# A change to a kernel

A Trainium2 kernel in raw Bass. Each change is traced through the code before it is run; then its result is given, and at the end why.

## The inputs

From the reference program:

~~~python
D_MODEL = 1024
BATCH = 1
SEQ = 512
DEPTH = 1
N_META = 16
HEAD_DIM = 64
SWA_Q_HEADS = D_MODEL // (2 * HEAD_DIM)
SWA_KV_HEADS = max(SWA_Q_HEADS // 4, 1)
SWA_GROUP = SWA_Q_HEADS // SWA_KV_HEADS
FOX_HEADS = D_MODEL // (2 * HEAD_DIM)
SWA_Q_W = SWA_Q_HEADS * HEAD_DIM
SWA_KV_W = SWA_KV_HEADS * HEAD_DIM
FOX_W = FOX_HEADS * HEAD_DIM
D_MIX = SWA_Q_W + FOX_W
OFF_QA = SWA_Q_W
OFF_KA = OFF_QA + SWA_KV_W
OFF_VA = OFF_KA + SWA_KV_W
OFF_QB = OFF_VA + FOX_W
OFF_KB = OFF_QB + FOX_W
OFF_VB = OFF_KB + FOX_W
D_PROJ = OFF_VB + FOX_HEADS
WINDOW = 128
BLOCK = 128
N_BUCKETS = 32
MAX_DISTANCE = 128
D_FF = -(-8 * D_MODEL // (3 * 256)) * 256
EPS = 1e-6
NEG_INF = -1e30
CHUNK = 64
A_HEADS = 8
A_DK = 128
A_DV = 128
A_QK = A_HEADS * A_DK
A_V = A_HEADS * A_DV
CONV_W = 4
CONV_CH = 2 * A_QK + A_V
B_HEADS = 8
B_DK = 128
B_DV = 128
B_K = B_HEADS * B_DK
B_V = B_HEADS * B_DV
IN_SPLITS = (A_QK, A_QK, A_V, A_HEADS, A_HEADS, A_V, B_K, B_V, B_K, B_V, D_MODEL, D_MODEL)
def setup_inputs(seed=0):
    out = dict(first_inputs(seed))
    for name, value in second_inputs(seed + 1).items():
        if name != "x":
            out[name + "_2"] = value
    return out
def setup_inputs(seed=0):
    import zlib
    import numpy as np
    out = dict(_drawn_inputs(seed))
    spreads = {}
    factors = {'sinks': 8.0,
     'norm1_2': 4.811,
     'a_onorm_2': 19.729,
     'b_lower_bound_2': 31.036,
     'b_onorm_2': 64.0,
     'norm2_2': 30.224,
     'final_norm_2': 8.08}
    for name, (base, spread) in spreads.items():
        noise = np.random.default_rng([zlib.crc32(name.encode()), seed]).standard_normal(out[name].shape)
        drawn = base * np.exp(spread * noise) if base else spread * noise
        out[name] = jnp.asarray(drawn.astype(out[name].dtype))
    for name, factor in factors.items():
        out[name] = (out[name] * factor).astype(out[name].dtype)
    return out
~~~

## The kernel

This version passes the check below. Parts that the changes do not touch are left out, as marked.

~~~python
from contextlib import ExitStack
import numpy as np
import concourse.bass as bass
from concourse import mybir
F32 = mybir.dt.float32
F32R = mybir.dt.float32r
I32 = mybir.dt.int32
U32 = mybir.dt.uint32
ALU = mybir.AluOpType
ACT = mybir.ActivationFunctionType
AX = mybir.AxisListType.X
P = 128
# ... lines 13 to 18 left out
TT = SEQ // P
HD = 64
H = 8
# ... lines 22 to 26 left out
FT = DFF // P
EPS = 1e-6
NEG = -1e30
C = P
# ... lines 31 to 36 stand in the diff
TOPK = 16
NKEYS = 128
NEXP = NKEYS * NKEYS
PAIRS = PH * TOPK
# ... lines 41 to 45 left out
RING = 4
# ... lines 47 to 57 left out
for _name, _n in STREAM:
    TILE[_name] = _at
    _at += {"in1": DENSE_IN + 3 + MIXED_IN, "gate_up": 0, "down": DT, "b_i": 8 // PAIR}.get(_name, _n)
FIRST_OF = {}
_at = 0
for _name, _n in STREAM:
    FIRST_OF[_name] = _at
    _at += _n
# ... lines 66 to 72 stand in the diff
CONST_W = _at
TOE_W = 2 * WIN + WIN - 1
TOE_M = L + META - 1
TOE = 1024
PARAM = {}
_at = 0
for _name, _w in [("ln_pre_mix", DT), ("ln_post_mix", DT), ("ln_pre_ffn", DT), ("ln_post_ffn", DT),
# ... lines 80 to 82 left out
    PARAM[_name] = (_at, _at + _w)
    _at += _w
PARAM_W = _at
def build(nc, xT, weights, params, beta_alpha_w, consts, toeplitz, sinks, keys, final_norm, experts, out):
    with ExitStack() as ctx:
# ... lines 88 to 91 left out
        low_rest = nc.dram_tensor("low_rest", [P, DT, SEQ], F32, kind="Internal")
        h_rest = nc.dram_tensor("h_rest", [P, DT, SEQ], F32, kind="Internal")
        row_copy = nc.dram_tensor("decay_rows", [2, TT, H, P], F32, kind="Internal")
        scratch = nc.dram_tensor("toeplitz_rows", [H, TOE], F32, kind="Internal")
        ps = ctx.enter_context(nc.psum_tensor("ps", [P, 8, 512], F32))
# ... lines 97 to 117 left out
        QUERY_W = 4
# ... lines 119 to 128 left out
        gtmp = sb("gtmp", [P, 2, L])
        small = sb("small", [P, 64])
        def const(name):
            a, b = CONST[name]
            return con[:, a:b]
        def param(name):
            a, b = PARAM[name]
# ... lines 136 to 141 stand in the diff
        slot = DT * SEQ
        flat_h = h_all[:, :, :].rearrange("p k t -> p (k t)")
        def region(at, *shape):
            n = int(np.prod(shape))
            v = arena[:, at:at + n] if at < 8 * slot else flat_h[:, at - 8 * slot:at - 8 * slot + n]
            if len(shape) == 2:
                v = v.rearrange("p (a b) -> p a b", b=shape[1])
            if len(shape) == 3:
                v = v.rearrange("p (a b c) -> p a b c", b=shape[1], c=shape[2])
            return v
        B = [at * slot for at in range(9)]
        query_w = region(at_query_w, QUERY_W * DT, P).rearrange("p (c k) m -> p c k m", k=DT)
        at = 0
# ... lines 155 to 172 left out
        at = 8 * slot + 2 * (L + 2)
# ... lines 174 to 187 left out
        def blocks(n):
            return region(B[n], TT, H, P)
# ... lines 190 to 213 left out
        hi_ready = sem("hi_ready")
        w_ready = sem("w_ready")
# ... lines 216 to 255 left out
        conv_done = sem("conv_done")
        silu_done = sem("silu_done")
        s = {name: sem(name) for name in (
# ... lines 259 to 265 stand in the diff
            "dots", "gelu", "coef", "gates_set", "diag", "v_used", "y_ready", "y_act", "y_out", "stored")}
        uv_in = [sem(f"uv_in{i}") for i in range(UV)]
        uv_first = [sem(f"uv_first{i}") for i in range(8)]
        OFF_RING = FIRST_OF["pq"] + RING
# ... lines 270 to 279 left out
        ITEMS = [(tt, 0, pair) for pair in range(4) for tt in range(1, TT + 1)]
        ITEMS += [(tt, 1, pair) for tt in range(1, TT) for pair in range(2)]
        ITEMS += [(tt, 1, pair) for tt, pair in ((3, 2), (4, 0), (3, 3), (4, 1), (2, 2), (4, 2), (2, 3), (4, 3), (1, 2), (1, 3))]
        MIXED = [(0, 2), (0, 3), (1, 0), (1, 1), (1, 2), (1, 3)]
        MIXED_AT = [(n, j) for n in range(22) for j in range(2 if n < 16 or n % 3 == 0 else 3)]
        assert len(MIXED_AT) == MIXED_IN * DT
        MIXED_END = {MIXED_AT[DT * j + DT - 1]: j for j in range(MIXED_IN)}
        def mixed_before(kind, pair):
            return 1 + DENSE_IN + 3 + MIXED.index((kind, pair)) + 1 if (kind, pair) in MIXED else 0
        def item(n):
            tt, kind, pair = ITEMS[n]
            q0, qn = META + P * (tt - 1), P
            first = max(1, tt - 1) if kind == 0 else 1
            tiles = [(t, META + P * (t - 1)) for t in range(first, tt + 1)]
            keys = k1[:, 0] if kind == 0 else k1[:, 1 + pair]
            heads = slice(pair, pair + 5, 4) if kind == 0 else slice(2 * pair, 2 * pair + 2)
            return tt, kind, pair, q0, qn, tiles, P * len(tiles), q1[:, pair + 4 * kind, q0:q0 + qn], keys, heads
        FIRST = META + 3 * P
# ... lines 298 to 302 left out
        at = ROWS * 2 * D
# ... lines 304 to 347 left out
        def piece(p):
            n = max(0, p - 1)
            heads = slice(p, p + 1) if p < 2 else slice(0, 2)
            bank = (6, 5)[p] if p < 2 else 6 + n % 2
            return n // PARTS, n % PARTS, heads, range(2 * heads.start, 2 * heads.stop), bank
        LAST_PAIR = TT * PAIRS // 2 - 1
# ... lines 354 to 363 stand in the diff
        for u in range(len(HALVES_AFTER)):
            for n in range(sum(HALVES_AFTER[:u]), sum(HALVES_AFTER[:u + 1])):
                if n % 2:
# ... lines 367 to 376 left out
        def _(sp):
# ... lines 378 to 389 left out
            for n in range(RING + rounds * RING, CHUNKS):
                if OFF_RING <= n < OFF_RING + QUERY_W:
                    continue
                before = n - RING if n < OFF_RING or n >= OFF_RING + QUERY_W + RING else n - RING - QUERY_W
                sp.wait_ge(chunk_done, before + 1)
# ... lines 395 to 406 left out
        def _(pe):
            mm, tr = nc.tensor.matmul, nc.tensor.transpose
# ... lines 409 to 474 left out
            def sum_tile(src, k):
                count["sq"] += 1
                pe.wait_ge(sq_ready, count["sq"])
                width = src.shape[-1]
# ... lines 479 to 488 left out
            def last_sums(src):
# ... lines 490 to 494 left out
                mm(ps[:, 6, :], ones, src[:, DT - 1, :], start=False, stop=True).then_inc(sumsq_ready, 1)
# ... lines 496 to 537 left out
            flip = const("flip")
# ... lines 539 to 542 left out
            mm(ps[:, 4, :], flip, flat_m[:, P:5 * P], start=True, stop=True).then_inc(toe_ready, 1)
            meet(pe, 2)
            def scores(n):
                tt, kind, pair, q0, qn, tiles, real, q, keys, heads = item(n)
                p = n % 2
                if (kind, pair) in MIXED:
                    pe.wait_ge(evac, mixed_before(kind, pair))
# ... lines 550 to 556 left out
                for h in range(2):
                    for b, c0, k0, kn in spans:
                        out_ = ps[0:qn, b + h, c0:c0 + kn] if b < 6 else ps[0:qn, 6, P * h:P * h + P]
                        last = mm(out_, q, keys[:, h, k0:k0 + kn], start=True, stop=True)
                last.then_inc(scores_ready, 1)
            def turn(n):
                tt, kind, pair, q0, qn, tiles, real, q, keys, heads = item(n)
# ... lines 564 to 568 left out
                for h in range(2):
                    last = tr(ps[0:META, 4 + h, 3 * P:3 * P + qn], prob[0:qn, n % 3, h, 0:META], ident[0:qn, 0:qn])
                    for j in range(len(tiles)):
                        out_ = ps[:, 4 + h, j * P:(j + 1) * P] if j < 3 else ps[:, 7, (2 + h) * P:(3 + h) * P]
                        last = tr(out_, prob[:, n % 3, h, META + j * P:META + (j + 1) * P], ident)
                last.then_inc(probsT_ready, 1)
            def weigh(n):
                tt, kind, pair, q0, qn, tiles, real, q, keys, heads = item(n)
# ... lines 577 to 686 left out
            turned = 0
            def turn_group(source, bank, after=2):
                nonlocal turned
                if after and turned >= after:
                    pe.wait_ge(s["tr_taken"], turned - after + 1)
                for j in range(4):
                    last = tr(ps[:, bank, j * P:(j + 1) * P], source(j), ident)
                last.then_inc(s["tr_ready"], 1)
                turned += 1
            def by_token(T_):
                return lambda g, j: T_[:, 4 * (g % 2) + j, (g // 2) * P:(g // 2 + 1) * P]
            def beside(n):
# ... lines 699 to 706 left out
                if n in (21, 22):
                    pe.wait_ge(s["l2_rstd"], 4)
                    pe.wait_ge(silu_done, 20)
# ... lines 710 to 721 left out
            def turn_keys(g):
                turn_group(lambda j: by_token(KT)(g, j), g % 2)
            pe.wait_ge(s["l2_done"], 4)
            pe.wait_ge(s["tr_taken"], 2)
            pe.wait_ge(s["glast_taken"], 1)
            for g in range(2):
                products(g, KT, KK_BANKS, s["kk_taken"]).then_inc(s["kk_ready"], 1)
            pe.wait_ge(evac, TILE["a_q"] + 24)
            for g in range(2):
                pe.wait_ge(s["tr_taken"], 3 + g)
                products(g, QT, KQ_BANKS, s["kq_taken"]).then_inc(s["kq_ready"], 1)
                turn_keys(g)
            for g in range(2, 8):
                products(g, KT, KK_BANKS, s["kk_taken"]).then_inc(s["kk_ready"], 1)
                products(g, QT, KQ_BANKS, s["kq_taken"]).then_inc(s["kq_ready"], 1)
                turn_keys(g)
                if g < 4:
# ... lines 739 to 803 stand in the diff
                if g >= 2:
                    pe.wait_ge(s["uw_taken"], g - 1)
                if g >= 4:
                    pe.wait_ge(s["bc_taken"], g - 3)
                mm(ps[:, 4 + g % 4, :], sel[0:H, g, :], rowE[0:H, :], start=True, stop=True).then_inc(s["bc_ready"], 1)
                for j in range(4):
                    mm(ps[:, g % 2, j * P:(j + 1) * P], grp(XT, g, j), grp(VB, g, j), start=True, stop=True)
                    last = mm(ps[:, 2 + g % 2, j * P:(j + 1) * P], grp(KG, g, j), grp(XT, g, j), start=True, stop=True)
                last.then_inc(s["uw_ready"], 1)
            meet(pe, 9)
            QD, AT, WT, U = tokens(0), blocks(4), blocks(1), blocks(5)
            UPDATES = 2 * (NC - 1)
            def sum_chunk(done, c):
# ... lines 817 to 819 left out
                for g in range(2):
                    last = mm(ps[:, 6 + g, :], ones, normr[:, 4 * g:4 * g + 4, c * C:(c + 1) * C], start=True, stop=True)
                last.then_inc(s["l2_sum"], 1)
            normr = region(B[2], 8, SEQ)
# ... lines 824 to 945 left out
            def key_scores(p):
                t, part, heads, lists, bank = piece(p)
# ... lines 948 to 985 left out
            def residual(t):
                for half in range(2):
                    for j in range(3):
                        mm(ps[:, 2 * (t % 2) + half, j * P:(j + 1) * P], h_all[:, 4 * half + j, META + t * P:META + (t + 1) * P],
                           ident, start=False, stop=False)
            def residual_end(t):
                for half in range(2):
                    last = mm(ps[:, 2 * (t % 2) + half, 3 * P:4 * P], h_all[:, 4 * half + 3, META + t * P:META + (t + 1) * P],
                              ident, start=False, stop=True)
# ... lines 995 to 1020 left out
            for pair in range(PAIRS // 2):
# ... lines 1022 to 1031 left out
                for e in (2 * pair, 2 * pair + 1):
                    at, rows_ = buffer(e)
# ... lines 1034 to 1039 left out
            for n in range(PARTS, NPARTS):
# ... lines 1041 to 1046 left out
                for e in range(n * PART, n * PART + PART):
                    if e == n * PART + UV and n % PARTS == 1:
                        residual(t)
                    if e == TT * PAIRS - UV:
                        for half in range(2):
                            mm(ps[:, yb + half, 3 * P:4 * P], h_all[:, 4 * half + 3, META + t * P:META + (t + 1) * P],
                               ident, start=False, stop=False)
                    at, rows_ = buffer(e)
# ... lines 1055 to 1062 left out
        def _(act):
# ... lines 1064 to 1081 left out
            def tile():
                arrive()
                ahead()
# ... lines 1085 to 1101 left out
            def inverse_root(width, rstd=rstd):
# ... lines 1103 to 1108 left out
                fn(rstd[:, 0:width], rstd[:, 0:width], ACT.Exp, scale=-0.5).then_inc(rstd_ready, 1)
# ... lines 1110 to 1187 left out
            def exps(n):
                tt, kind, pair, q0, qn, tiles, real, q, keys, heads = item(n)
# ... lines 1190 to 1197 left out
            def take_turned(n):
                tt, kind, pair, q0, qn, tiles, real, q, keys, heads = item(n)
# ... lines 1200 to 1209 left out
            def take_mixed(n):
                tt, kind, pair, q0, qn, tiles, real, q, keys, heads = item(n)
# ... lines 1212 to 1214 left out
            def take_queries(n, j):
                if (n, j) not in MIXED_END:
                    return
                kind, pair = MIXED[MIXED_END[n, j]]
                count["chunk"] += 1
                act.wait_ge(chunk_done, count["chunk"])
                fn(q1[:, pair + 4 * kind, META:L], ps[:, 6, :], ACT.Copy, scale=HD ** -0.5).then_inc(evac, 1)
# ... lines 1222 to 1254 left out
            for j in range(2):
                act.wait_ge(gate_scaled, j + 1)
                fn(gtmp[:, j, META:L], gtmp[:, j, META:L], ACT.Silu).then_inc(gated, 1)
# ... lines 1258 to 1265 left out
            with act.Fori(0, FT // 2 - 1) as i:
                for j in range(2):
                    upper_ahead(i, 2 * j)
                    act.wait_ge(gate_scaled, i * 2 + (j + 3))
                    fn(gtmp[:, j, META:L], gtmp[:, j, META:L], ACT.Silu).then_inc(gated, 1)
# ... lines 1271 to 1295 left out
            DEC, VB, KG, KD = blocks(4), blocks(6), blocks(7), blocks(3)
# ... lines 1297 to 1307 left out
            def take_v(g, t, half, b):
                act.wait_ge(s["tr_ready"], g + 1)
# ... lines 1310 to 1312 left out
                last.then_inc(s["tr_taken"], 1)
            def beside(n):
# ... lines 1315 to 1348 left out
                if n in (4, 8, 12, 16):
                    act.wait_ge(silu_done, n)
# ... lines 1351 to 1356 left out
            def take_keys(g):
                act.wait_ge(s["tr_ready"], (4, 5, 6, 9, 12, 13, 14, 15)[g] + 1)
# ... lines 1359 to 1364 left out
                last.then_inc(s["tr_taken"], 1)
            act.wait_ge(h_moved, 16)
            for n in range(25):
# ... lines 1368 to 1380 left out
                if n >= 1:
                    act.wait_ge(conv_done, n)
                    fn(dst3[(n - 1) // 8][:, (n - 1) % 8, :], acc[:, (n - 1) % 2, :], ACT.Silu).then_inc(silu_done, 1)
# ... lines 1384 to 1392 left out
            for g in range(4, 8):
                take_keys(g)
            def quad(A, g):
# ... lines 1396 to 1427 stand in the diff
                act.wait_ge(s["uw_ready"], g + 1)
                fn(quad(U, g), bank(g % 2), ACT.Copy)
                fn(quad(WT, g), bank(2 + g % 2), ACT.Copy).then_inc(s["uw_taken"], 1)
# ... lines 1431 to 1436 left out
            def outputs(OT, done, roots, low):
                for c in range(NC):
                    cs = slice(c * C, (c + 1) * C)
# ... lines 1440 to 1456 left out
            def gates_of(name, func, full=None, hi=None, roots=None):
                for n in range(8 + (full is not None)):
# ... lines 1459 to 1471 left out
                    fn(gtmp[:, at % 2, 0:SEQ], ps[:, bank_of(name, n), :], func).then_inc(gated, 1)
# ... lines 1473 to 1495 left out
            def join_blocks(u):
                m, half = LEVELS[u // 2 - 1], u % 2
                for t in range(TT):
                    n = TT * u + t
                    act.wait_ge(s["lev_mm"], n + 1)
                    for j0 in range(0, P, 2 * m):
                        rows_, cols = slice(j0, j0 + m), slice(j0 + m, j0 + 2 * m)
# ... lines 1503 to 1506 left out
            for u in range(2 * len(LEVELS) + 2):
                act.wait_ge(s["lev_diff"], u + 1)
                Eh = E[:, 4 * (u % 2):4 * (u % 2) + 4, :]
                if u < 2 * len(LEVELS):
                    m = LEVELS[u // 2]
# ... lines 1512 to 1524 left out
            KD2 = blocks(7)
            for half in range(2):
                hs = slice(4 * half, 4 * half + 4)
# ... lines 1528 to 1534 stand in the diff
            act.dma_start(h_all[:, :, META:L], h_rest.ap()).then_inc(h_moved, 16)
            act.dma_start(tokens(6), low_rest.ap()).then_inc(low_moved, 16)
            OBt = tokens(3)
            normr = region(B[4], 8, SEQ)
# ... lines 1539 to 1559 left out
            def gate_exp(p):
                t, part, heads, lists, bank = piece(p)
# ... lines 1562 to 1599 left out
            for pair in range(TT * PAIRS // 2):
                t = pair // (PAIRS // 2)
                first = 2 * pair
                act.wait_ge(s["gates_set"], 1 if first < TOPK else 2 if first < PART else first // PART + 2)
                for i, n in ((0, 1), (1, 1)) if pair == LAST_PAIR else ((0, 2),):
# ... lines 1605 to 1614 left out
                    for j in range(n):
                        act.wait_ge(s["coef"], first + i + j + 1)
                        fn(diag[:, g + j, :], ident, ACT.Copy, scale=coef[:, g + j:g + j + 1]).then_inc(s["diag"], 1)
# ... lines 1618 to 1628 left out
        def _(dve):
# ... lines 1630 to 1700 left out
            def logits(n):
                tt, kind, pair, q0, qn, tiles, real, q, keys, heads = item(n)
# ... lines 1703 to 1712 left out
                else:
                    link(v.tensor_tensor(neg_own[0:qn, heads, 0:qn], neg[0:qn, heads, w - qn:w],
                                         causal[0:qn, 0:qn].unsqueeze(1).to_broadcast([qn, 2, qn]), ALU.add))
                    own = ps[0:qn, 2 * p:2 * p + 2, w - qn:w] if w <= FIRST else ps[:, 6, 0:2 * P].rearrange("p (s k) -> p s k", s=2)
# ... lines 1717 to 1726 left out
            def probs(n):
                tt, kind, pair, q0, qn, tiles, real, q, keys, heads = item(n)
# ... lines 1729 to 1734 left out
            def take_mixed(n):
                tt, kind, pair, q0, qn, tiles, real, q, keys, heads = item(n)
                dve.wait_ge(mixed, n + 1)
                v.tensor_copy(mix1[HD:P, pair + 4 * kind, q0:q0 + qn], ps[HD:P, 7, P:P + qn]).then_inc(mixed_taken, 1)
# ... lines 1739 to 1750 left out
            def lower_ff(k):
                count["xhi"] += 1
                dve.wait_ge(xhi_ready, count["xhi"])
                v.scalar_tensor_tensor(low2[:, k, :], hx[:, k, :], param("ln_pre_ffn")[:, k:k + 1],
                                       hi2[:, k, :].bitcast(F32), ALU.mult, ALU.subtract).then_inc(norm_ready, 1)
# ... lines 1756 to 1760 left out
            def gated_unit(j, m, gated_at, chunks_at):
# ... lines 1762 to 1769 left out
                v.tensor_tensor(ff[:, m, :], ff[:, m, :], rstd_ff.unsqueeze(1), ALU.mult).then_inc(ff_done, 1)
# ... lines 1771 to 1793 left out
            DEC, LT, QD = blocks(4), blocks(5), tokens(0)
# ... lines 1795 to 1799 left out
            def beside(n):
# ... lines 1801 to 1805 left out
                if n == 1:
# ... lines 1807 to 1813 left out
                    v.tensor_tensor(rowX[0:H, :].rearrange("p (c i) -> p c i", i=C), g3[:, :, C - 1:C].to_broadcast([H, NC, C]),
                                    g3, ALU.subtract).then_inc(s["row_dve"], 1)
# ... lines 1816 to 1827 left out
                if n >= 16:
                    hd = n - 16
                    dve.wait_ge(s["dec_exp"], TT)
                    v.tensor_tensor(LT[:, :, hd, :], DEC[:, :, hd, :], LT[:, :, hd, :], ALU.mult)
# ... lines 1832 to 1835 left out
            for n in range(24):
# ... lines 1837 to 1839 left out
                if n >= 2:
                    dve.wait_ge(silu_done, n - 1)
# ... lines 1842 to 1848 left out
                beside(n)
            dve.drain().then_inc(phase, 1)
            def quad(A, g):
# ... lines 1852 to 1902 stand in the diff
                v.tensor_tensor(QD[:, hd, :], QD[:, hd, :], ps[:, 4 + hd % 4, :], ALU.mult).then_inc(s["bc_taken"], 1)
            meet(dve, 9)
            U, OA = blocks(5), tokens(8)
            UPDATES = 2 * (NC - 1)
# ... lines 1907 to 1911 left out
            def update(c, g, b):
                if c == 0:
                    last = v.tensor_copy(state[:, 4 * g:4 * g + 4, :], bank(b))
# ... lines 1915 to 1920 left out
            normr = region(B[2], 8, SEQ)
# ... lines 1922 to 1973 left out
            def join(u):
# ... lines 1975 to 1977 left out
                for t in (0, 2):
# ... lines 1979 to 1981 left out
                    found = ps[:, n % LBANKS:n % LBANKS + 2, :].rearrange("p b (j m) -> p b j m", m=P)
# ... lines 1983 to 1987 left out
            def diff(u):
# ... lines 1989 to 1991 left out
                if u >= 2 * len(LEVELS):
                    hs = slice(4 * (u % 2), 4 * (u % 2) + 4)
                    b3, e3 = (A[:, hs, :].rearrange("p h (n w) -> p (h n) w", w=C) for A in (BC, E))
                    v.tensor_tensor(e3, b3[:, :, C - 1:C].to_broadcast([P, 4 * NC, C]), b3, ALU.subtract).then_inc(s["lev_diff"], 1)
# ... lines 1996 to 2001 left out
                v.tensor_tensor(e4, b4, ref, ALU.subtract).then_inc(s["lev_diff"], 1)
# ... lines 2003 to 2021 left out
            for half in range(2):
                hs = slice(4 * half, 4 * half + 4)
                dve.wait_ge(s["lev_exp"], 2 * len(LEVELS) + half + 1)
                dve.wait_ge(s["lev_mm"], TT * (2 * len(LEVELS) + half + 1))
                v.tensor_tensor(KQ[:, hs, :], KB[:, hs, :], E[:, hs, :], ALU.mult).then_inc(s["hb_dve"], 1)
            for half in range(2):
                hs = slice(4 * half, 4 * half + 4)
                dve.wait_ge(s["lev_exp"], 2 * len(LEVELS) + 2 + half + 1)
# ... lines 2030 to 2052 left out
            for n in range(8):
                g_ = gate("g_b", n)
                link(v.tensor_tensor(g_, YA[:, n, :], g_, ALU.mult))
                v.tensor_tensor(MX[:, n, :], MX[:, n, :], g_, ALU.add).then_inc(evac, 1)
# ... lines 2057 to 2061 left out
            def lower_scaled(n):
                count["xhi"] += 1
                dve.wait_ge(xhi_ready, count["xhi"])
                v.scalar_tensor_tensor(parts(3)[:, n, :], hx[:, n, :], param("norm2")[:, n:n + 1], hi2[:, n, :].bitcast(F32),
                                       ALU.mult, ALU.subtract).then_inc(norm_ready, 1)
# ... lines 2067 to 2079 left out
            def gates_of_piece(p):
                t, part, heads, lists, bank = piece(p)
                return gates[:, t, part * PART:(part + 1) * PART].rearrange("p (a b) -> p a b", b=TOPK)[:, heads, :]
            def best(p, step):
                t, part, heads, lists, bank = piece(p)
# ... lines 2085 to 2122 left out
                if step == 8:
                    for h in these:
                        last = v.max_index(pos_u[:, h, 8:16], best_v[:, h, 8:16], left[:, h, :])
                    v.tensor_tensor(gt, best_v[:, heads, :], best_v[:, heads, 0:1].to_broadcast([P, len(these), TOPK]),
                                    ALU.subtract).then_inc(s["gate_in"], 1)
# ... lines 2128 to 2169 left out
            def query_weight_low(n):
                raw, low, landed, count_of = home(n)
                dve.wait_ge(hi_ready, n + 1)
                v.tensor_tensor(low, raw, w_hi[:, n % PAIR].bitcast(F32), ALU.subtract).then_inc(query_low, 1)
            query_weight_low(BY_DVE)
            query_weight_low(BY_DVE + 1)
            for pair in range(TT * PAIRS // 2):
# ... lines 2177 to 2180 left out
                for part in ((both[0:1], both[1:2]) if pair == LAST_PAIR else (both,)):
                    if part[0] == SWITCH:
                        dve.wait_ge(s["gelu"], SWITCH // 2)
                    for e in part:
                        at, rows_ = buffer(e)
# ... lines 2186 to 2203 left out
        def _(pool):
            g_ = nc.gpsimd
            g_.memset(k1, 0.0).then_inc(keys_zeroed, 1)
            def lower(n, wait):
                raw, low, landed, count_of = home(n)
                pool.wait_ge(hi_ready, wait)
                g_.tensor_tensor(low, raw, w_hi[:, n % PAIR].bitcast(F32), ALU.subtract
                                 ).then_inc(w_ready, 1)
            def lower_all(first, last):
                up, down = first + (-first) % RING, last - last % RING
                for n in range(first, up):
                    lower(n, n + 1)
                with pool.Fori(0, (down - up) // RING) as i:
                    for j in range(RING):
                        lower(j, i * RING + (up + j + 1))
                for n in range(down, last):
# ... lines 2220 to 2225 stand in the diff
                hs = slice(4 * (u % 2), 4 * (u % 2) + 4)
                pool.wait_ge(s["lev_exp"], u + 1)
                if u >= 2:
                    pool.wait_ge(s["lev_mm"], TT * (u + 1))
                late = [A[:, hs, :].rearrange("p h (n w) -> p (h n) w", w=2 * LEVELS[u // 2])[:, :, LEVELS[u // 2]:]
                        for A in (KQ, QB, E)]
                g_.tensor_tensor(*late, ALU.mult).then_inc(s["lev_q"], 1)
            queries_at = FIRST_OF["pq"]
            lower_all(values_at + 8 + PAIR, queries_at + 4)
            def gather(e, rows, landed):
                if e == 0:
                    pool.wait_ge(s["idx_ready"], 1)
                elif e == TOPK:
                    pool.wait_ge(s["idx_ready"], 2)
                elif e % PART == 0:
                    pool.wait_ge(s["idx_ready"], e // PART + 2)
                t, col = e // PAIRS, e % PAIRS
                g_.indirect_dma_start(rows, None, experts, bass.IndirectOffsetOnAxis(ap=idxu[:, t, col:col + 1], axis=0)
# ... lines 2244 to 2261 left out
def shape_constants():
    con = np.zeros((P, CONST_W), np.float32)
    def put(name, value, rows=P):
        a, b = CONST[name]
        con[:rows, a:b] = value.reshape(rows, b - a)
    j, i = np.arange(P)[:, None], np.arange(P)[None, :]
    put("ident", (j == i).astype(np.float32))
    put("flip", (j + i == P - 1).astype(np.float32))
# ... lines 2270 to 2277 stand in the diff
    def bucket(n):
        exact = BUCKETS // 2
        if n < exact:
            return n
        return min(exact + int(np.log(n / exact) / np.log(MAX_DISTANCE / exact) * (BUCKETS - exact)), BUCKETS - 1)
    toe = np.zeros((P, TOE), np.float32)
# ... lines 2284 to 2290 left out
def weight_stream(w_in, w_out, w_gate_up, w_down, w_in2, branch_a, branch_b, w_out2, w_pq):
# ... lines 2292 to 2295 left out
    heads = [4 * half + m for m in range(4) for half in range(2)]
    head_cols = np.concatenate([np.arange(HD * hd, HD * hd + HD) for hd in heads])
# ... lines 2298 to 2322 left out
def small_parameters(w):
    par = np.zeros((P, PARAM_W), np.float32)
    def put(name, value):
        a, b = PARAM[name]
        value = value.reshape(value.shape[0], b - a)
        par[:value.shape[0], a:b] = value
# ... lines 2329 to 2373 left out
~~~

## The check

Each version is built for the chip and then run in the instruction-level simulator with its race detector on. The run must end, and the outputs must be finite and agree with the reference within bounds. A version can fail by a data race, a semaphore race, a deadlock, NaN or inf, wrong values, a read of memory that it has not written, or a refusal by the build. The simulator fills memory that was never written with NaN and refuses most reads of bytes that still belong to an earlier tile.

## Change 1, to the kernel above

~~~diff
--- before.py
+++ after.py
@@ -31,6 +31,9 @@
 NC = SEQ // C
 LEVELS = [1, 2, 4, 8, 16, 32, 64]
 BLOCKED = 3
+JOINED = 4
+BLK = P // 2
+BLOCK_LEVELS = 6
 LBANKS = 6
 MASKED = 8 * (len(LEVELS) + 1 - BLOCKED)
 PH = 8
@@ -66,7 +69,7 @@
 CONV0, CONV1 = FIRST_OF["a_q"], FIRST_OF["a_gate"]
 CONST = {}
 _at = 0
-for _name, _w in [("ident", P), ("flip", P), ("ones", P), ("causal", P), ("decay_causal", P), ("level", P * len(LEVELS)),
+for _name, _w in [("ident", P), ("flip", P), ("ones", P), ("causal", P), ("decay_causal", P), ("level", P * JOINED), ("level64", (BLOCK_LEVELS + 1) * BLK),
                   ("sel", H * P), ("reset", SEQ), ("iota16", TOPK)]:
     CONST[_name] = (_at, _at + _w)
     _at += _w
@@ -136,6 +139,7 @@
             return par[:, a:b]
         ident, ones, causal = const("ident"), const("ones"), const("causal")
         level_mask = const("level").rearrange("p (l i) -> p l i", i=P)
+        block_mask = const("level64").rearrange("p (l i) -> p l i", i=BLK)
         sel = const("sel").rearrange("p (h i) -> p h i", i=P)
         conv_w = param("conv").rearrange("p (t j) -> p t j", j=4)
         w_f = param("w_f").rearrange("p (k h) -> p k h", h=H)
@@ -259,7 +263,7 @@
             "rows_out", "rows_in", "l2_sq", "l2_sum", "l2_rstd", "l2_done", "small_mm", "row_act", "row_dve", "rowT_ready",
             "rowT_taken", "bc_ready", "bc_taken", "glast_taken", "dec_set", "dec_exp", "kk_ready", "kk_taken", "kq_ready", "kq_taken",
             "tr_ready", "tr_taken", "inv_first", "inv_set", "inv_t", "inv_t_taken", "inv_x", "inv_x_taken", "inv_mask",
-            "inv_turn", "inv_turn_taken",
+            "inv_turn", "inv_turn_taken", "corner_zeroed",
             "uw_ready", "uw_taken", "ks_ready", "vnew_ready", "kv_ready", "os_ready", "o_taken", "state_ready",
             "lev_diff", "lev_exp", "lev_k", "lev_q", "lev_mm", "lev_taken", "lev_block", "hb_dve", "hb_act",
             "gain_set", "tok_sum", "sc_mm", "sc_taken", "idx_ready", "gate_in", "gate_exp", "tok_mm", "tok_out",
@@ -354,10 +358,20 @@
         def buffer(e):
             n = e - SWITCH
             return (e % UV0, first_rows[e % UV0]) if e < SWITCH else (n % UV, rows_of[n % UV])
+        XC = region(B[1], TT, H, BLK)
+        T1L = region(B[1] + TT * H * BLK, TT, H, BLK)
+        T1C = region(B[8], TT, H, BLK // 2)
+        XTC = region(B[8] + TT * H * BLK // 2, TT, H, BLK)
+        LAST = len(LEVELS) - 1
         def early_half(columns, m):
             return columns.rearrange("p (n w) -> p n w", w=2 * m)[:, :, 0:m]
-        HALF = P // 2
-        T_BANKS, X_BANKS, TURN_BANKS = (0, 1, 6), (2, 3, 7), (4, 5)
+        def by_head(first_bank, width):
+            heads = ps[:, first_bank:first_bank + 2, :].rearrange("p b (j c) -> p (b j) c", c=P)
+            return heads[:, :, 0:width]
+        INVERSE_ORDER = [("t", 0), ("t", 1), ("t", 2), ("t", 3), ("x", 0), ("x", 1), ("turn", 0), ("x", 2), ("turn", 1),
+                         ("x", 3), ("turn", 2), ("turn", 3)]
+        def inverse_banks(kind, q):
+            return 2 * (INVERSE_ORDER.index((kind, q)) % 4)
         KK_BANKS, KQ_BANKS = (4, 7), (5, 6)
         HALVES_AFTER = [0, 2, 2, 2] + [1] * 8 + [2, 0, 0, 0]
         CHUNK_AFTER = {}
@@ -739,65 +753,92 @@
                     pe.wait_ge(silu_done, 24)
                     for t in (2 * g - 4, 2 * g - 3):
                         turn_group(lambda j: VT[:, 4 + j, t * P:(t + 1) * P], 2 + t % 2)
-            X, XT, T1, LT = blocks(1), blocks(2), blocks(8), blocks(5)
+            XT, LT = blocks(2), blocks(5)
             def grp(A, g, j):
                 return A[:, g // 2, 4 * (g % 2) + j, :]
-            def first_turn(g):
-                pe.wait_ge(s["inv_set"], g + 1)
-                turn_group(lambda j: grp(XT, g, j), 2 + g % 2)
-            def early_product(lv, g):
-                n, m = 8 * (lv - 1) + g, LEVELS[lv]
-                pe.wait_ge(s["inv_mask"], n + 1)
-                if n >= 3:
-                    pe.wait_ge(s["inv_t_taken"], n - 2)
-                if lv == 1:
-                    pe.wait_ge(s["tr_taken"], 16 + g + 1)
+            def block_tiles():
+                for flip in range(2):
+                    for j in range(4):
+                        for side in range(2):
+                            b = side ^ flip
+                            yield 4 * side + j, b, slice(BLK * b, BLK * b + BLK)
+            def out_of(bank, h, rows_, width):
+                return ps[rows_, bank + h // 4, (h % 4) * P:(h % 4) * P + width]
+            def turn_blocks(bank, source, q):
+                for h, b, r in block_tiles():
+                    last = mm(out_of(bank, h, r, BLK), source[r, q, h, :], ident[r, BLK * b:BLK * b + BLK], start=True, stop=True)
+                last.then_inc(s["inv_turn"], 1)
+            def first_turn(q):
+                pe.wait_ge(s["inv_set"], 2 * q + 2)
+                if q == 0:
+                    pe.wait_ge(s["tr_taken"], turned)
+                if q == 2:
+                    pe.wait_ge(s["kk_taken"], 8)
+                    pe.wait_ge(s["kq_taken"], 8)
+                turn_blocks(2 * q, XTC, q)
+            def wait_for_banks(lv, kind, q):
+                at = INVERSE_ORDER.index((kind, q)) - 4
+                if at < 0 and lv == 1:
+                    pe.wait_ge(s["inv_turn_taken"], q + 1)
+                    return
+                before, of = INVERSE_ORDER[at]
+                level_of = lv if at >= 0 else lv - 1
+                if before == "turn":
+                    pe.wait_ge(s["inv_turn_taken"], TT * level_of + of + 1)
+                elif before == "x":
+                    pe.wait_ge(s["inv_x_taken"], TT * (level_of - 1) + of + 1)
                 else:
-                    pe.wait_ge(s["inv_x_taken"], 8 * (lv - 2) + g + 1)
-                for j in range(4):
-                    out_ = ps[:, T_BANKS[n % 3], j * HALF:(j + 1) * HALF].rearrange("p (n w) -> p n w", w=m)
-                    last = mm(out_, gtmp[:, g % 2, j * P:(j + 1) * P], early_half(grp(X, g, j), m), start=True, stop=True)
+                    pe.wait_ge(s["inv_t_taken"], TT * (level_of - 1) + of + 1)
+            def early_product(lv, q):
+                n, m = TT * (lv - 1) + q, LEVELS[lv]
+                wait_for_banks(lv, "t", q)
+                if lv < LAST:
+                    pe.wait_ge(s["inv_mask"], n + 1)
+                if lv > 1:
+                    pe.wait_ge(s["inv_x_taken"], n - TT + 1)
+                bank = inverse_banks("t", q)
+                if lv == LAST:
+                    for h in range(H):
+                        last = mm(out_of(bank, h, slice(BLK, P), BLK), LT[0:BLK, q, h, BLK:P], XC[0:BLK, q, h, :], start=True, stop=True)
+                else:
+                    for h, b, r in block_tiles():
+                        last = mm(out_of(bank, h, r, BLK // 2).rearrange("p (n w) -> p n w", w=m),
+                                  gtmp[r, q % 2, h * BLK:(h + 1) * BLK], early_half(XC[r, q, h, :], m), start=True, stop=True)
                 last.then_inc(s["inv_t"], 1)
-            for g in range(6):
-                first_turn(g)
-            for g in range(2):
-                early_product(1, g)
-            for g in range(6, 8):
-                first_turn(g)
-            def inverse_turn(lv, g):
-                n = 8 * (lv - 1) + g
-                pe.wait_ge(s["inv_x_taken"], n + 1)
-                if n >= 2:
-                    pe.wait_ge(s["inv_turn_taken"], n - 1)
-                for j in range(4):
-                    last = tr(ps[:, TURN_BANKS[n % 2], j * P:(j + 1) * P], grp(X, g, j), ident)
-                last.then_inc(s["inv_turn"], 1)
-            for lv in range(1, len(LEVELS)):
-                last_level = lv == len(LEVELS) - 1
-                for g in range(2 if lv == 1 else 0, 8):
-                    early_product(lv, g)
-                if lv == 1:
-                    pe.wait_ge(s["tr_taken"], 24)
-                for g in range(8):
-                    n = 8 * (lv - 1) + g
-                    pe.wait_ge(s["inv_t_taken"], n + 1)
-                    if n >= 3:
-                        pe.wait_ge(s["inv_x_taken"], n - 2)
-                    if lv > 1:
-                        pe.wait_ge(s["inv_turn_taken"], 8 * (lv - 2) + g + 1)
-                    for j in range(4):
-                        t1 = grp(T1, g, j)[:, 0:HALF]
-                        if last_level:
-                            last = mm(ps[0:HALF, X_BANKS[n % 3], j * HALF:(j + 1) * HALF], t1, grp(XT, g, j)[:, HALF:P],
-                                      start=True, stop=True)
-                        else:
-                            last = mm(ps[:, X_BANKS[n % 3], j * HALF:(j + 1) * HALF], grp(XT, g, j), t1, start=True, stop=True)
-                    last.then_inc(s["inv_x"], 1)
-                    if g >= 2 and not last_level:
-                        inverse_turn(lv, g - 2)
-                if not last_level:
-                    inverse_turn(lv, 6)
-                    inverse_turn(lv, 7)
+            def correction(lv, q):
+                n = TT * (lv - 1) + q
+                pe.wait_ge(s["inv_t_taken"], n + 1)
+                if lv > 1:
+                    pe.wait_ge(s["inv_turn_taken"], TT * (lv - 1) + q + 1)
+                if lv < LAST:
+                    wait_for_banks(lv, "x", q)
+                    bank = inverse_banks("x", q)
+                    for h, b, r in block_tiles():
+                        last = mm(out_of(bank, h, r, BLK // 2), XTC[r, q, h, :], T1C[r, q, h, :], start=True, stop=True)
+                else:
+                    for h in range(H):
+                        last = mm(out_of(2 * q, h, slice(0, BLK), BLK), T1L[BLK:P, q, h, :], XT[BLK:P, q, h, BLK:P],
+                                  start=True, stop=True)
+                last.then_inc(s["inv_x"], 1)
+            def inverse_turn(lv, q):
+                wait_for_banks(lv, "turn", q)
+                pe.wait_ge(s["inv_x_taken"], TT * (lv - 1) + q + 1)
+                turn_blocks(inverse_banks("turn", q), XC, q)
+            for q in range(TT):
+                first_turn(q)
+            for lv in range(1, LAST):
+                for q in range(TT):
+                    early_product(lv, q)
+                correction(lv, 0)
+                for q in range(1, TT):
+                    correction(lv, q)
+                    inverse_turn(lv, q - 1)
+                inverse_turn(lv, TT - 1)
+            for q in range(TT):
+                early_product(LAST, q)
+            for q in range(TT):
+                correction(LAST, q)
+            pe.wait_ge(s["corner_zeroed"], 1)
             meet(pe, 8)
             VB, KG, KD = blocks(6), blocks(7), blocks(3)
             for g in range(8):
@@ -1396,32 +1437,38 @@
                 return A[:, g // 2, 4 * (g % 2):4 * (g % 2) + 4, :]
             def bank(b):
                 return ps[:, b, :].rearrange("p (j m) -> p j m", m=P)
-            X, XT, T1 = blocks(1), blocks(2), blocks(8)
-            def take_first(g):
-                act.wait_ge(s["tr_ready"], 16 + g + 1)
-                fn(quad(X, g), bank(2 + g % 2), ACT.Copy).then_inc(s["tr_taken"], 1)
-            def take_product(lv, g):
-                n = 8 * (lv - 1) + g
+            XT = blocks(2)
+            def take_turn(lv, q):
+                act.wait_ge(s["inv_turn"], TT * lv + q + 1)
+                if lv == 0:
+                    last = fn(XC[:, q], by_head(2 * q, BLK), ACT.Copy)
+                else:
+                    found = by_head(inverse_banks("turn", q), BLK)
+                    if lv < LAST - 1:
+                        last = fn(XTC[:, q], found, ACT.Copy)
+                    else:
+                        for r in (slice(0, BLK), slice(BLK, P)):
+                            last = fn(XT[r, q, :, r], found[r], ACT.Copy)
+                last.then_inc(s["inv_turn_taken"], 1)
+            def take_product(lv, q):
+                n = TT * (lv - 1) + q
                 act.wait_ge(s["inv_t"], n + 1)
-                if n >= 8:
-                    act.wait_ge(s["inv_x"], n - 7)
-                fn(quad(T1, g)[:, :, 0:HALF], ps[:, T_BANKS[n % 3], 0:4 * HALF].rearrange("p (j m) -> p j m", m=HALF), ACT.Copy
-                   ).then_inc(s["inv_t_taken"], 1)
-            for g in range(6):
-                take_first(g)
-            for g in range(2):
-                take_product(1, g)
-            for g in range(6, 8):
-                take_first(g)
-            for lv in range(1, len(LEVELS)):
-                for g in range(2 if lv == 1 else 0, 8):
-                    take_product(lv, g)
-                if lv == len(LEVELS) - 1:
-                    break
-                for g in range(8):
-                    n = 8 * (lv - 1) + g
-                    act.wait_ge(s["inv_turn"], n + 1)
-                    fn(quad(XT, g), bank(TURN_BANKS[n % 2]), ACT.Copy).then_inc(s["inv_turn_taken"], 1)
+                if 1 < lv < LAST:
+                    act.wait_ge(s["inv_x"], n - TT + 1)
+                if lv < LAST:
+                    last = fn(T1C[:, q], by_head(inverse_banks("t", q), BLK // 2), ACT.Copy)
+                else:
+                    last = fn(T1L[BLK:P, q], by_head(inverse_banks("t", q), BLK)[BLK:P], ACT.Copy)
+                last.then_inc(s["inv_t_taken"], 1)
+            for q in range(TT):
+                take_turn(0, q)
+            for lv in range(1, LAST):
+                for q in range(TT):
+                    take_product(lv, q)
+                for q in range(TT):
+                    take_turn(lv, q)
+            for q in range(TT):
+                take_product(LAST, q)
             meet(act, 8)
             U, WT = blocks(5), blocks(1)
             for g in range(8):
@@ -1528,7 +1575,7 @@
                 act.wait_ge(s["hb_dve"], half + 1)
                 fn(E[:, hs, :], BC[:, hs, :], ACT.Exp).then_inc(s["lev_exp"], 1)
                 for t in range(TT):
-                    act.wait_ge(s["tr_ready"], 24 + TT * half + t + 1)
+                    act.wait_ge(s["tr_ready"], 16 + TT * half + t + 1)
                     fn(KD2[:, t, hs, :], bank(4 + t % 2), ACT.Copy).then_inc(s["tr_taken"], 1)
             fn(glast[:, :, :], BC[:, :, C - 1:SEQ:C], ACT.Exp)
             meet(act, 14)
@@ -1852,51 +1899,56 @@
                 return A[:, g // 2, 4 * (g % 2):4 * (g % 2) + 4, :]
             def bank(b):
                 return ps[:, b, :].rearrange("p (j m) -> p j m", m=P)
-            X, XT = blocks(1), blocks(2)
+            XT = blocks(2)
             def masks(m, w):
                 return level_mask[:, m:m + 1, :].to_broadcast([P, w, P])
-            ib = ident.unsqueeze(1).to_broadcast([P, 4, P])
-            def mask_level(lv, g):
-                n = 8 * (lv - 1) + g
+            def own_blocks(A, g):
+                return A[:, g // 2, 4 * (g % 2):4 * (g % 2) + 4, 0:BLK]
+            def block_masks(lv, w):
+                return block_mask[:, lv:lv + 1, :].to_broadcast([P, w, BLK])
+            def mask_level(lv, q):
+                n = TT * (lv - 1) + q
                 if n >= 2:
                     dve.wait_ge(s["inv_t"], n - 1)
-                v.tensor_tensor(gtmp[:, g % 2, 0:4 * P].rearrange("p (j m) -> p j m", m=P), quad(LT, g),
-                                masks(lv, 4), ALU.mult).then_inc(s["inv_mask"], 1)
+                v.tensor_tensor(gtmp[:, q % 2, 0:H * BLK].rearrange("p (h i) -> p h i", i=BLK), LT[:, q, :, 0:BLK],
+                                block_masks(lv, H), ALU.mult).then_inc(s["inv_mask"], 1)
+            upper_rows, lower_rows = slice(0, BLK), slice(BLK, P)
+            dve.wait_ge(silu_done, 24)
             for g in range(11):
                 if g < 8:
                     dve.wait_ge(s["kk_ready"], g + 1)
-                    v.tensor_tensor(quad(LT, g), bank(KK_BANKS[g % 2]), quad(LT, g), ALU.mult).then_inc(s["kk_taken"], 1)
+                    kk, lt = bank(KK_BANKS[g % 2]), quad(LT, g)
+                    v.tensor_tensor(lt[upper_rows], kk[upper_rows], lt[upper_rows], ALU.mult)
+                    v.tensor_tensor(lt[lower_rows, :, 0:BLK], kk[lower_rows, :, BLK:P], lt[lower_rows, :, BLK:P], ALU.mult
+                                    ).then_inc(s["kk_taken"], 1)
                     dve.wait_ge(s["kq_ready"], g + 1)
                     v.tensor_tensor(quad(DEC, g), bank(KQ_BANKS[g % 2]), quad(DEC, g), ALU.mult).then_inc(s["kq_taken"], 1)
-                if g in (2, 6):
-                    dve.wait_ge(s["tr_ready"], 4 if g == 2 else 12)
                 if 2 <= g < 10:
                     dve.wait_ge(s["kk_taken"], g - 1)
-                    v.tensor_tensor(quad(XT, g - 2), quad(LT, g - 2), masks(0, 4), ALU.mult).then_inc(s["inv_first"], 1)
+                    v.tensor_tensor(own_blocks(XTC, g - 2), own_blocks(LT, g - 2), block_masks(0, 4), ALU.mult
+                                    ).then_inc(s["inv_first"], 1)
                 if g >= 3:
                     dve.wait_ge(s["inv_first"], g - 2)
-                    v.tensor_tensor(quad(XT, g - 3), ib, quad(XT, g - 3), ALU.subtract).then_inc(s["inv_set"], 1)
+                    v.tensor_tensor(own_blocks(XTC, g - 3), block_masks(BLOCK_LEVELS, 4), own_blocks(XTC, g - 3), ALU.subtract
+                                    ).then_inc(s["inv_set"], 1)
                 if g == 8:
-                    for first in range(2):
-                        mask_level(1, first)
-            for lv in range(1, len(LEVELS)):
-                last_level, m = lv == len(LEVELS) - 1, LEVELS[lv]
-                for g in range(2, 8):
-                    mask_level(lv, g)
-                for g in range(8):
-                    n = 8 * (lv - 1) + g
-                    dve.wait_ge(s["inv_x"], n + 1)
-                    if lv == 1 and g == 0:
-                        dve.wait_ge(s["tr_taken"], 24)
-                    if last_level:
-                        corner = quad(XT, g)[0:HALF, :, HALF:P]
-                        change = ps[0:HALF, X_BANKS[n % 3], 0:4 * HALF].rearrange("p (j w) -> p j w", w=HALF)
-                    else:
-                        corner = quad(X, g).rearrange("p j (n w) -> p j n w", w=2 * m)[:, :, :, 0:m]
-                        change = ps[:, X_BANKS[n % 3], 0:4 * HALF].rearrange("p (j n w) -> p j n w", j=4, w=m)
+                    for q in range(2):
+                        mask_level(1, q)
+            for lv in range(1, LAST):
+                m = LEVELS[lv]
+                for q in range(2, TT):
+                    mask_level(lv, q)
+                for q in range(TT):
+                    dve.wait_ge(s["inv_x"], TT * (lv - 1) + q + 1)
+                    corner = XC[:, q].rearrange("p h (n w) -> p h n w", w=2 * m)[:, :, :, 0:m]
+                    change = by_head(inverse_banks("x", q), BLK // 2).rearrange("p h (n w) -> p h n w", w=m)
                     v.tensor_tensor(corner, corner, change, ALU.subtract).then_inc(s["inv_x_taken"], 1)
-                    if g in (4, 5) and not last_level:
-                        mask_level(lv + 1, g - 4)
+                    if q >= 2 and lv < LAST - 1:
+                        mask_level(lv + 1, q - 2)
+            for q in range(TT):
+                dve.wait_ge(s["inv_x"], TT * (LAST - 1) + q + 1)
+                v.tensor_scalar(XT[upper_rows, q, :, BLK:P], by_head(2 * q, BLK)[upper_rows], -1.0, None, ALU.mult
+                                ).then_inc(s["inv_x_taken"], 1)
             meet(dve, 8)
             for hd in range(H):
                 dve.wait_ge(s["bc_ready"], hd + 1)
@@ -2220,6 +2272,9 @@
                     lower(n, n + 1)
             values_at = FIRST_OF["b_i"]
             lower_all(0, CONV0)
+            pool.wait_ge(s["tr_ready"], 12)
+            g_.memset(blocks(2)[BLK:P, :, :, 0:BLK], 0.0).then_inc(s["corner_zeroed"], 1)
+            pool.wait_ge(s["corner_zeroed"], 1)
             lower_all(CONV1, values_at + PAIR)
             E, KQ, QB = tokens(0), tokens(8), tokens(6)
             for u in range(2 * len(LEVELS)):
@@ -2270,8 +2325,11 @@
     put("ones", np.ones((P, P), np.float32))
     put("causal", np.where(i <= j, np.float32(0), np.float32(NEG)))
     put("decay_causal", np.where(j <= i, np.float32(0), np.float32(NEG)))
-    put("level", np.stack([((j // (2 * m) == i // (2 * m)) & (j % (2 * m) < m) & (i % (2 * m) >= m)).astype(np.float32)
-                           for m in LEVELS], 1))
+    level = np.stack([((j // (2 * m) == i // (2 * m)) & (j % (2 * m) < m) & (i % (2 * m) >= m)).astype(np.float32)
+                      for m in LEVELS], 1)
+    put("level", level[:, :JOINED])
+    own = np.concatenate([level[:BLK, :BLOCK_LEVELS, :BLK], np.eye(BLK, dtype=np.float32)[:, None]], 1)
+    put("level64", np.tile(own, (2, 1, 1)))
     put("sel", np.repeat(np.eye(H, dtype=np.float32)[:, :, None], P, 2), H)
     put("reset", np.tile((np.arange(SEQ) % C != 0).astype(np.float32), (P, 1)))
     put("iota16", np.tile(np.arange(TOPK, dtype=np.float32), (P, 1)))
~~~

### Trace

1. Hunks in order.
   - Constants: adds `JOINED`, `BLK`=64 and `BLOCK_LEVELS`=6. `level` shrinks to 4 masks and `level64` (7 × 64) is new. A `block_mask` view and a semaphore `corner_zeroed` are added.
   - Regions: `XC` and `T1L` in B[1], `T1C` and `XTC` in B[8]. `by_head`, `INVERSE_ORDER` and `inverse_banks` replace `T_BANKS`, `X_BANKS` and `TURN_BANKS`.
   - PE: the inverse is rewritten over tokens q = 0..3 with 64-wide diagonal blocks.
   - ACT: `take_turn` and `take_product` are rewritten; a later `tr_ready` base goes from 24 to 16.
   - DVE: LT is packed, masks are per block, and corners go into XC and XT.
   - Pool: a memset of a corner of blocks(2).
   - Host: the mask data.

2. Constants. `level[:, :JOINED]` is [128,4,128], 512 columns, matching `P * JOINED`. `own` is [64,6,64] joined with [64,1,64], tiled to [128,7,64], 448 columns, matching `(BLOCK_LEVELS + 1) * BLK`. The net growth is 64 columns, 256 bytes a partition, so no sum is formed. Does another user index `level_mask` at 4 or above? `BLOCKED = 3` of seven levels and `MASKED` of 8×5 fit masked levels 0..3, but the users stand in left-out lines.

3. Region sizes. XC takes 4·8·64 = 2048 and T1L starts at +2048, filling slot B[1] of 4096. T1C takes 1024 at B[8], and XTC runs from +1024 to +3072. There is no overlap.

4. Previous contents of B[1]. ACT first writes XC in `take_turn(0, q)` after `inv_turn` ≥ q+1. That increment sits on PE matmuls issued after the last product and `turn_keys(7)`, and the Trainium skill's TensorE page says matmuls complete in program order. The old reads of that slot by PE are over.

5. Previous contents of B[8]. DVE writes XTC from g=2. The slot held the conv staging, and ACT's silu reads `acc`. The new `dve.wait_ge(silu_done, 24)` covers the last silu. DVE's own conv reads are earlier in its FIFO, before its `dve.drain()`. What else lies there is in left-out lines; the old T1 also spread over the whole slot, though it was written later.

6. LT packing. For g=0, `lt[upper_rows]` becomes kk·lt over all 128 columns. Then `lt[lower_rows, :, 0:BLK]` takes kk·lt of lower columns 64..127. That leaves diagonal block 0 above, diagonal block 1 below it in the same columns, and the off-diagonal block in upper columns 64..127. Each operand of the lower instruction starts at partition 64, and only one comes from PSUM. `kk_taken` is on the second instruction, and the engine is strict FIFO. XTC group 0 waits for `kk_taken` ≥ 1 and `inv_set` follows `inv_first` ≥ 1, so the same-engine read-after-write is held by semaphores.

7. First turns. `first_turn(q)` uses banks 2q and 2q+1 and waits for `inv_set` ≥ 2q+2, that is groups 2q and 2q+1. The `take_keys` list ends at index 15, so `turned` is 16, and `tr_taken` ≥ 16 frees banks 0..3. For q=2, `kk_taken` and `kq_taken` ≥ 8 free 4..7. Can DVE reach 8 without the inverse? In its loop `mask_level(1, 0)` and `(1, 1)` have n < 2 and wait for nothing from PE, so all eight groups go through.

8. Bank rotation. Indices mod 4 give t0..t3 at 0,2,4,6; x0 at 0, x1 at 2, turn0 at 4, x2 at 6, turn1 at 0, x3 at 2, turn2 at 4, turn3 at 6. PE emits t0..t3, x0, x1, turn0, x2, turn1, x3, turn2, turn3, the same order. Trips:
   - lv=1 t0: `inv_turn_taken` ≥ 1, the first turn's bank.
   - lv=1 turn1: predecessor x0, `inv_x_taken` ≥ 1.
   - lv=3 t1: index −3 is x3 of level 2, `inv_x_taken` ≥ 8, correct.
   - lv=5 turn2: turn0 of level 5, `inv_turn_taken` ≥ 21, which is 4·5+0+1.
   - lv=6 t3: turn3 of level 5, ≥ 24. `correction(6, q)` reuses bank 2q after `inv_t_taken` ≥ 20+q+1, the take of that very bank.

9. Could row tiles collide in PSUM? `block_tiles` alternates b=0 in bank+0 with b=1 in bank+1, then flips. Output rows equal the input row block, so the two row tiles always write different quadrants, even at the flip. The PSUM page measures collisions per bank × quadrant. In the last level every product uses one row tile per phase, and t3 (banks 6,7) is followed by a correction in 0,1. No collision is found.

10. Data flow at a middle trip, lv=2, q=1, n=5. The product waits for `inv_mask` ≥ 6 and `inv_x_taken` ≥ 2. ACT waits for `inv_x` ≥ 2 before overwriting T1C[1], whose reader was correction (1,1). The correction waits for `inv_t_taken` ≥ 6 and `inv_turn_taken` ≥ 6, so XTC[1] is the turned level 1. DVE waits for `inv_x` ≥ 6 and updates XC; the early product that read XC precedes it on PE. The turn waits for `inv_x_taken` ≥ 6. ACT then writes XTC behind `inv_turn`, after the correction's read on PE.

11. gtmp reuse. `mask_level(2, 0)` has n=4 and waits for `inv_t` ≥ 3, the product that read slot 0 last; `mask_level(2, 1)` waits for 4. At lv=4 it prepares level 5, and `lv < LAST - 1` stops there; level 6 needs no mask. Is that a cycle? Masks 0,1 of the next level come after corrections 2,3, whose inputs do not depend on them. None forms.

12. Arithmetic. Level 0 gives I − L₁ transposed, and `turn_blocks` gives X. Each level subtracts X·L·X in the early columns; [64,32/m,m] matches on both sides, and `by_head(..., 32)` matches `out_of`. Last: LT[0:64, 64:128] transposed times X11 lands on rows 64..127; T1Lᵀ·X22ᵀ lands on rows 0..63; × −1 goes to XT's upper right. The diagonal blocks come from `take_turn(5, q)`. This is the block inverse.

13. The lower-left corner of XT. Pool memsets blocks(2)[64:128, :, :, 0:64] after `tr_ready` ≥ 12. Is the V data there still needed? Turn indices 0..3, 7, 8, 10, 11 are V, by the keys list (4,5,6,9,12..15), so all V reads are complete at 12. ACT and DVE write other quarters of XT. PE waits for `corner_zeroed` ≥ 1 before phase 9 reads XT. Would Pool's wait stall PE? It delays lowering from `CONV1` on, chunks that follow the conv; the PE code that emits index 11 waits for nothing printed from those.

14. Turn counts afterwards. Eight old turns used `tr_ready`, so 24 becomes 16 in the later ACT wait, and PE's own throttle follows `turned`. DVE's old `tr_taken` 24 wait is gone with its loop. No printed stale count remains.

15. Weighing. No fault is found on the printed lines. The riskiest new access is DVE's early write of XTC into B[8], closed by `dve.wait_ge(silu_done, 24)` as far as the printed lines show; next is Pool's memset, closed by `tr_ready` 12 and `corner_zeroed`. Left-out users of B[8] or of `level_mask` carry the remaining risk. The forecast is a pass.

Verdict before the run: it passes the check (chance of passing: 83 in 100).

### Result

The version passed the check. It also gave the right result on a Trainium2 chip.

## Why change 1 passed

A near version failed with a data race:

~~~text
RaceCondition: Serialization hazard (Pool instruction with Q7 core 0 writing SBUF partitions 64-79 then Pool instruction with Q7 core 4 writing SBUF partitions 64-79): the earlier instruction is Pool instruction #124 and engine Pool is only synchronized with Pool instructions through #123 when the current instruction issues; two Q7 cores both reading, or both writing, the same 16 SBUF partitions at the same time can corrupt data and hang the Pool engine (seen on trn2 hardware). Make the Pool engine wait for the earlier instruction's completion before it issues the current one.
Earlier instruction:
[cut]
~~~

From that version to this one:

~~~diff
--- before.py
+++ after.py
@@ -2275,4 +2275,5 @@
             pool.wait_ge(s["tr_ready"], 12)
             g_.memset(blocks(2)[BLK:P, :, :, 0:BLK], 0.0).then_inc(s["corner_zeroed"], 1)
+            pool.wait_ge(s["corner_zeroed"], 1)
             lower_all(CONV1, values_at + PAIR)
             E, KQ, QB = tokens(0), tokens(8), tokens(6)
~~~

The likeliest place to break was the new Pool memset, `g_.memset(blocks(2)[BLK:P, :, :, 0:BLK], 0.0)`. Its operand starts at partition 64. Q7 cores are counted from the operand's start partition, so core 0 writes partitions 64-79. The next Pool compute work, from `lower_all(CONV1, values_at + PAIR)`, likely starts at partition 0, so there core 4 writes partitions 64-79.

The rule, from the message, is that two cores must not both write the same 16 partitions at once, so Pool has to wait for the earlier instruction to complete. The GPSIMD page supplies the reason: consecutive Pool instructions are no barrier between the cores.

The near version lacked only `pool.wait_ge(s["corner_zeroed"], 1)`. Its message names exactly core 0, then core 4, on partitions 64-79, with Pool "only synchronized with Pool instructions through #123" against #124. The message is cut, so the second instruction is likely, not certainly, the first `g_.tensor_tensor` of that lowering. The added line waits on the memset's own completion increment before more Pool work issues. On the other side, the passing run shows no such hazard between the memset and the Pool work before it; "through #123" speaks only of the moment when the later instruction issues.

The trace in hindsight. The outcome was right, but the deciding risk was missed. Step 13 examined the memset against V reads, other writers of XT and the PE reader. It did not test it against the next Pool instruction, and neither it nor step 1 mentions `pool.wait_ge(s["corner_zeroed"], 1)`. Step 15 credits `corner_zeroed` without saying that Pool itself waits on it.



Steps 2, 5 and 13 rested partly on left-out lines: users of `level_mask`, what B[8] held, and where V lies. The pass shows no checked fault from these in this version; the right result on the chip agrees for that run.

To carry over. When a Pool instruction with a non-zero start partition is added beside others starting at 0, work out which Q7 core serves each group of 16 partitions, and look for a Pool wait on the earlier instruction's completion before the next one issues.
